# A change to a kernel

A Trainium2 kernel in raw Bass. Each change is traced through the code before it is run; then its result is given, and at the end why.

## The inputs

From the reference program:

~~~python
D_MODEL = 1024
BATCH = 1
SEQ = 256
DEPTH = 2
DEC_BATCH = 8
DEC_SEQ = 8
PAST_LEN = 2048
PAGE_SIZE = 128
BRANCH_W = D_MODEL
N_BRANCH = 3
D_FF = ((8 * D_MODEL // 3 + 127) // 128) * 128
CHUNK = 128
EPS = 1e-6
RET_HEADS = 8
RET_DK = BRANCH_W // RET_HEADS
RET_DV = BRANCH_W // RET_HEADS
RET_GN_EPS = 1e-5
ROPE_BASE = 10000.0
SSM_HEADDIM = 64
SSM_HEADS = BRANCH_W // SSM_HEADDIM
SSM_GROUPS = 2
SSM_STATE = 128
CONV_W = 4
CONV_DIM = BRANCH_W + 2 * SSM_GROUPS * SSM_STATE
RWKV_HEADDIM = 64
RWKV_HEADS = BRANCH_W // RWKV_HEADDIM
LORA_W = 64
LORA_A = 64
LORA_G = 128
RWKV_PROJ = 3 * BRANCH_W + LORA_W + LORA_A + LORA_G
RWKV_GN_EPS = 64e-5
N_MEM = 256
X_HEADS = 4
X_HEAD_DIM = D_MODEL // X_HEADS
RET_PROJ = 4 * BRANCH_W
SSM_PROJ = BRANCH_W + CONV_DIM + SSM_HEADS
GATE_PROJ = N_BRANCH * D_MODEL
PROJ = RET_PROJ + SSM_PROJ + RWKV_PROJ + GATE_PROJ
PROJ_SPLITS = [RET_PROJ, RET_PROJ + SSM_PROJ, RET_PROJ + SSM_PROJ + RWKV_PROJ]
~~~

The reference program's inputs, by name, type and shape:

~~~text
x_prompt: float32 [1, 256, 1024]
x_sample: float32 [8, 8, 1024]
mem_prompt: float32 [1, 256, 1024]
state_ret: float32 [2, 8, 8, 128, 128]
state_ssm: float32 [2, 8, 16, 64, 128]
state_conv: float32 [2, 8, 3, 1536]
state_rwkv: float32 [2, 8, 16, 64, 64]
state_shift: float32 [2, 8, 1, 3328]
cache_mem_k: float32 [2, 8, 256, 4, 256]
cache_mem_v: float32 [2, 8, 256, 4, 256]
ffa_norm: float32 [2, 1024]
ffa_w1: float32 [2, 1024, 2816]
ffa_w3: float32 [2, 1024, 2816]
ffa_w2: float32 [2, 2816, 1024]
mix_norm: float32 [2, 1024]
w_in: float32 [2, 1024, 13072]
ssm_conv_w: float32 [2, 4, 1536]
ssm_conv_b: float32 [2, 1536]
ssm_dt_bias: float32 [2, 16]
ssm_a_log: float32 [2, 16]
ssm_d: float32 [2, 16]
ssm_norm: float32 [2, 1024]
rwkv_mu: float32 [2, 3328]
rwkv_w0: float32 [2, 1024]
rwkv_w_w2: float32 [2, 64, 1024]
rwkv_a0: float32 [2, 1024]
rwkv_w_a2: float32 [2, 64, 1024]
rwkv_w_g2: float32 [2, 128, 1024]
rwkv_k_k: float32 [2, 1024]
rwkv_k_a: float32 [2, 1024]
rwkv_r_k: float32 [2, 16, 64]
rwkv_lnx_g: float32 [2, 1024]
rwkv_lnx_b: float32 [2, 1024]
w_branch: float32 [2, 3, 1024, 1024]
w_out: float32 [2, 1024, 1024]
xattn_norm: float32 [2, 1024]
mem_norm: float32 [2, 1024]
xattn_wq: float32 [2, 1024, 1024]
xattn_wk: float32 [2, 1024, 1024]
xattn_wv: float32 [2, 1024, 1024]
xattn_wo: float32 [2, 1024, 1024]
ffb_norm: float32 [2, 1024]
ffb_w1: float32 [2, 1024, 2816]
ffb_w3: float32 [2, 1024, 2816]
ffb_w2: float32 [2, 2816, 1024]
final_norm: float32 [1024]
~~~

## The kernel

This version passes the check below. Parts that the changes do not touch are left out, as marked.

~~~python
from contextlib import ExitStack, nullcontext
import math
import numpy as np
import concourse.bass as bass
from concourse import mybir
from concourse.alu_op_type import AluOpType as ALU
F32, F32R = mybir.dt.float32, mybir.dt.float32r
ACT = mybir.ActivationFunctionType
AX_X = mybir.AxisListType.X
P = 128
D = 1024
KT = D // P
L = 2
TP = 256
# ... lines 15 to 26 left out
NCH = TP // C64
LEVELS = 5
# ... lines 29 to 51 left out
AHEAD = 2
# ... lines 53 to 60 left out
RANK = {_p: _i for _i, _p in enumerate(SPLIT)}
# ... lines 62 to 67 left out
def constants():
# ... lines 69 to 91 left out
    for m in range(LEVELS + 1):
# ... lines 93 to 150 left out
    def mark(self, ins, marks, name):
        value = marks.hit(name)
        ins.then_inc(marks.sem, 1)
        self.eng.wait_ge(marks.sem, value)
# ... lines 155 to 165 left out
GROUPS = (0, 1)
# ... lines 167 to 169 left out
def two_ahead(first, then, n):
    return [(first, 0), (first, 1)] + [s for b in range(n) for s in ((then, b), (first, b + 2)) if s[1] < n]
def levels_of(c):
    return list(range(1, (SLEVELS if c == NCH else LEVELS) + 1))
def rwkv_steps(engine):
    out = []
    for c in range(NCH + 1):
# ... lines 177 to 183 stand in the diff
        for m in levels_of(c):
            add(("ux", m), "P")
            add(("y", m), "V")
            add(("xy", m), "P")
            add(("x", m), "V")
# ... lines 189 to 198 stand in the diff
        out += two_ahead("only", "updated", KT)
    if engine == "P":
        out += [("update", p) for p in range(KT)]
    return out
def ssd_steps(engine):
    out = {"P": ["tok"], "V": ["x", "u", "dt", "small", "tok", (0, "cumd")], "A": ["e", "ln", "exps", "negated"]}[engine]
    for tb in range(3):
# ... lines 206 to 210 left out
        if engine == "V":
            out += [(tb, "tr"), (tb, "xw")] + [(tb, "score", q) for q in range(4)] + [(tb, "y")]
            out += [(tb, "state"), (tb + 1, "cumd")] if tb < 2 else []
# ... lines 214 to 219 left out
    if engine == "V":
        out += ["gate", ("updated", 0), ("updated", 1), ("only", 2), ("updated", 2), ("updated", 3), ("only", 3),
                "done"] + [("updated", t) for t in range(4, NS)]
# ... lines 223 to 225 left out
def ret_steps(engine):
# ... lines 227 to 230 left out
    steps = [(tb, q) for tb in range(3) for q in range(2)]
    for m in range(6):
        out += [(*steps[m], "score")]
        out += [(*steps[m - 1], "out")] if 0 < m < 5 else []
# ... lines 235 to 260 left out
def build(nc, ins, outs):
    with ExitStack() as ctx:
# ... lines 263 to 274 left out
        omu = ctx.enter_context(nc.sbuf_tensor("omu", [P, RT], F32))
# ... lines 276 to 278 left out
        pendt = ctx.enter_context(nc.sbuf_tensor("chunk_decay", [P, KT * (NCH + NS)], F32))
        gp = ctx.enter_context(nc.psum_tensor("gemm_banks", [P, RING, 512], F32))
        mp = ctx.enter_context(nc.psum_tensor("mixer_banks", [P, 4, 512], F32))
        def bank(k):
            return mp[:, k, :] if k < 4 else gp[:, k - 4, :]
# ... lines 284 to 312 left out
        def head_rows(hh):
            return slice(64 * hh, 64 * hh + 64)
# ... lines 315 to 353 left out
        R = Region()
        mixed = R(RT, T)
        S = split(flat(mixed)[:, 24 * T:24 * T + KT * C64], KT, C64)
        AR = R(KT, NCH + 1, 2, C64)
        assert R.at >= FF_END
        Bt = R(KT, T)
# ... lines 360 to 367 stand in the diff
        r0 = Region(R.at)
        LW, Aa, E, E3 = [r0(KT, T) for _ in range(4)]
        Xc, XTc, Yc, RBc, RKc, Vc, Gc, SAc, YS, Lc, LkTc, Ktok, Btok = [R(KT, C64) for _ in range(13)]
        GSc = Lc
        samples_xy = Region(R.at - 13 * KT * C64)
        Vx, SAx = samples_xy(2, NS, C64), samples_xy(2, NS, C64)
        assert R.at <= AW - KT * T and r0.at <= AW - KT * T
        rw_g = rc
        pend, pends = split(pendt[:, 0:KT * NCH], KT, NCH), split(pendt[:, KT * NCH:], KT, NS)
        rr, kk_, vv = mixed[:, 0:8], mixed[:, 8:16], mixed[:, 16:24]
        wdad, gd = mixed[:, 24], mixed[:, 25]
        hsrc, hsize = {"rw": Bt}, {"rw": C64, "ret": P}
        def sample_state(b):
            return AR[:, :, b // 2, b % 2]
# ... lines 382 to 432 left out
        gated, own_act, own_dve = sem("gated"), sem("own_act"), sem("own_dve")
# ... lines 434 to 447 left out
        final_root, final_inv, final_done = (sem(f"final_{n}") for n in ("root", "inv", "done"))
# ... lines 449 to 464 left out
        rw = {e: marks(f"rwkv_{n}", rwkv_steps(e)) for e, n in (("P", "products"), ("V", "vector"), ("A", "copies"))}
# ... lines 466 to 472 left out
        ss = {e: marks(f"ssd_{n}", ssd_steps(e)) for e, n in (("P", "products"), ("V", "vector"), ("A", "scalar"))}
        rt = {e: marks(f"ret_{n}", ret_steps(e)) for e, n in (("P", "products"), ("V", "vector"), ("A", "scalar"))}
        gate_open = marks("gate_sigmoids", [0, 1, 2])
        at = {e: marks(f"att_{n}", att_steps(e)) for e, n in (("P", "products"), ("V", "vector"), ("A", "scalar"))}
# ... lines 477 to 504 left out
        def _(sp):
            sp.dma_start(x, ins["x"]).then_inc(x_here, 16)
            sp.dma_start(const[:], ins["const"]).then_inc(x_here, 16)
            def load(layer, slot, src, at, wait):
# ... lines 509 to 511 left out
                sp.dma_start(ring[:, slot, 0:n], src[layer, at]).then_inc(w_here[slot], 16)
# ... lines 513 to 515 left out
            with sp.Fori(0, L) as layer:
                at8 = at2 = 0
                filled = []
                for name, count in SEGS:
                    src, at0 = (ins["w2"], at2) if name in ("ffa2", "ffb2") else (ins["w"], at8)
# ... lines 521 to 526 left out
                    done = 0
                    if b == 0:
                        for c in range(RING):
                            load(layer, c, src, c, None)
                        done = RING
# ... lines 532 to 560 left out
        def _(pool):
            def save(dst, src):
                pool.dma_start(dst, src).then_inc(dma["stored"][0], 16)
# ... lines 564 to 576 left out
            with pool.Fori(0, L) as l:
# ... lines 578 to 582 left out
                pool.memset(bd, 0.0).then_inc(blocks_zeroed, 1)
# ... lines 584 to 594 left out
                for g in GROUPS:
                    pool.wait_ge(rw["V"].sem, rw["V"].value[(NCH - 1, "done", g)])
# ... lines 597 to 599 left out
                pool.wait_ge(rw["V"].sem, rw["V"].value[("updated", KT - 1)])
# ... lines 601 to 610 left out
                pool.wait_ge(hn_v.sem, hn_v.value[("rw", "done")])
# ... lines 612 to 620 left out
                pool.wait_ge(ss["V"].sem, ss["V"].value[(1, "state")])
                n += save(outs["p_ssm"][l], sst)
                for t, b in enumerate(IN_PAIRS):
                    if t == NS // 2:
                        pool.wait_ge(ss["V"].sem, ss["V"].value["done"])
                        pool.dma_start(outs["ssd"], rb).then_inc(dma["ssd_stored"][0], 16)
                    pool.wait_ge(ss["V"].sem, ss["V"].value[("updated", t)])
# ... lines 628 to 635 left out
                pool.wait_ge(rt["V"].sem, rt["V"].value[(1, 1, "out")])
                n += save(outs["p_ret"][l], Sp)
                for j in range(4):
                    if j == 1:
                        for s in range(STAGES):
                            pool.wait_ge(fill_stored[s], 16 * (FILLED // STAGES))
                        pool.wait_ge(hn_v.sem, hn_v.value[("ret", "done")])
# ... lines 643 to 646 left out
                    pool.wait_ge(rt["V"].sem, rt["V"].value[("update", j)])
# ... lines 648 to 670 left out
                pool.wait_ge(at["P"].sem, at["P"].value[("v", 1)])
# ... lines 672 to 677 left out
                    pool.wait_ge(at["P"].sem, at["P"].value[("s", 2 * NX + b - 6)])
                    load_k(b)
                for b in (5, 6, 7):
                    pool.wait_ge(at["P"].sem, at["P"].value[("o", 2 * NX + b - 5)])
# ... lines 682 to 689 left out
        def _(pe):
            mm, tr = nc.tensor.matmul, nc.tensor.transpose
            def projection(seg, n=T, tag=None):
                b, count = BASE[seg], dict(SEGS)[seg]
                def chunk(s, c, first):
                    pe.wait_ge(weights_high, c + (RANK[b] + 1))
                    pe.wait_ge(psum_free, c + (b + 1))
                    slot, dst = (RANK[b] + s) % AHEAD, gp[:, s, 0:n]
# ... lines 698 to 752 left out
            def fill(seg, count):
                for c in range(filled[seg], filled[seg] + count):
# ... lines 755 to 762 left out
                    slot, dst = RANK[pos] % AHEAD, fill_bank(seg, c)
# ... lines 764 to 777 left out
            def second_ff(seg):
                b, g0 = BASE[seg], gate_base[seg]
                for c in range(FT):
# ... lines 781 to 783 left out
                    for j, i, k in here:
# ... lines 785 to 788 left out
                        dst, w = gp[:, i % RING, 0:T], slice(j * P, (j + 1) * P)
                        mm(dst, w_high[:, slot, w], act_high[:, k], start=(k == 0), stop=False)
                        mm(dst, w_high[:, slot, w], act_low[:, k], start=False, stop=False)
                    pe.wait_ge(weights_split, RANK[b] + c + 1)
                    for j, i, k in here:
                        dst, w = gp[:, i % RING, 0:T], slice(j * P, (j + 1) * P)
                        ins_ = mm(dst, w_low[:, slot, w], act_high[:, k], start=False, stop=(k == FT - 1))
# ... lines 796 to 802 left out
            def sums(marks_, name, table, src, n=T, waits=(), at_=0):
                for m, v in waits:
                    pe.wait_ge(m, v)
                for k in range(KT):
                    ins_ = mm(mp[:, at_, 0:n], table, src(k), start=(k == 0), stop=(k == KT - 1))
# ... lines 808 to 815 left out
            def need(m, name):
                pe.wait_ge(m.sem, m.value[name])
            def lora(i):
# ... lines 819 to 823 left out
                c = slice(i * P, (i + 1) * P)
# ... lines 825 to 836 left out
            def tile_sums(marks_, name, table, src):
                for k in range(5):
                    ins_ = mm(bank(k), table, flat(src)[:, 512 * k:512 * k + 512], start=True, stop=True)
                hit(ins_, marks_, name)
            def gate_chunks(start, end):
                for c in range(start, end):
# ... lines 843 to 845 left out
                    slot, dst = RANK[pos] % AHEAD, gate_bank(c)
                    for k in range(KT):
                        w = slice(k * P, (k + 1) * P)
                        mm(dst, w_high[:, slot, w], in_high[:, k], start=(k == 0), stop=False)
                        mm(dst, w_high[:, slot, w], in_low[:, k], start=False, stop=False)
                    pe.wait_ge(weights_split, RANK[pos] + 1)
                    for k in range(KT):
                        w = slice(k * P, (k + 1) * P)
                        ins_ = mm(dst, w_low[:, slot, w], in_high[:, k], start=False, stop=(k == KT - 1))
# ... lines 855 to 857 left out
            def headnorm(tag, src, sq, table):
                tile_sums(hn_p, (tag, "mean"), K(table), src)
# ... lines 860 to 862 left out
            def rwkv():
# ... lines 864 to 867 left out
                fill("fill_rwkv", PREP_FILLS - 2)
                need(pre_v, "done")
                V, A, M = rw["V"], rw["A"], rw["P"]
                i2 = K("ident2")
                def heads(dst, w, src, start=True, stop=True):
                    for hh in range(2):
# ... lines 874 to 879 stand in the diff
                        for p in range(4 * g, 4 * g + 4):
                            q = p - 4 * g
                            ins_ = f(p, q)
                        hit(ins_, M, (c, name, g))
                    def view(g, k, lo, n=C64):
# ... lines 885 to 917 stand in the diff
                            each_pair(g, ("xy", m), xy)
                    if c == NCH:
                        arrived(pe, layer, "rwkv_states_here")
                        for g in GROUPS:
                            need(V, (c, ("x", SLEVELS), g))
                            def read(p, q):
                                for b in SAMPLES:
                                    for hh in range(2):
                                        r_ = head_rows(hh)
                                        ins_ = mm(split(view(g, 2, 0, 128)[r_, q], 2, C64)[:, :, b * SL:(b + 1) * SL],
                                                  sample_state(b)[r_, p], AR[r_, p, c, :, b * SL:(b + 1) * SL],
# ... lines 929 to 959 stand in the diff
                    need(V, ("only", p))
                    if p >= 2:
                        need(V, ("updated", p - 2))
                    st = bank(1 + 4 * (p % 2))[:, 0:512]
                    mm(st, Ktokbd[:, p], Vx[:, p % 2].rearrange("p a b -> p (a b)"), start=True, stop=False)
                    hit(mm(st, Btokbd[:, p], SAx[:, p % 2].rearrange("p a b -> p (a b)"), start=False, stop=True),
                        M, ("update", p))
                need(V, ("updated", KT - 1))
                headnorm("rw", Bt, E, "bones")
                fill("fill_rwkv", 4)
                need(hn_v, ("rw", "tail"))
            def ssd():
                V, A, M = ss["V"], ss["A"], ss["P"]
                def turn(tb):
                    c0, n = TBS[tb]
                    tc = slice(c0, c0 + n)
# ... lines 976 to 988 left out
                def cum(tb, q):
                    c0, n = TBS[tb]
                    if q < 2:
                        need(V, (tb, "cumd"))
                        need(A, "negated") if tb == 0 else need(V, (tb - 1, "state"))
# ... lines 994 to 1008 left out
                def read(tb):
# ... lines 1010 to 1014 left out
                    for g in range(2):
# ... lines 1016 to 1018 left out
                        else:
                            for b in IN_PAIRS:
                                rows = slice(32 * (b // 4), 32 * (b // 4) + 32)
# ... lines 1022 to 1039 left out
                def sample_update(j):
# ... lines 1041 to 1045 left out
                    for g in range(2):
                        for h in range(2):
                            rows = slice(32 * h, 32 * h + 32)
# ... lines 1049 to 1091 left out
            def retention():
# ... lines 1093 to 1104 left out
                steps = [(tb, q) for tb in range(3) for q in range(2)]
# ... lines 1106 to 1115 left out
                def out(m):
# ... lines 1117 to 1121 left out
                    for j in range(4):
                        hd = 4 * q + j
                        o = bank(2 + m % 2)[:, j * n:(j + 1) * n]
                        vt = vtk[0:n, tb, hd * P:(hd + 1) * P]
# ... lines 1126 to 1238 left out
                for name, u in att_steps("P"):
# ... lines 1240 to 1274 left out
        def _(act_):
            A_ = Engine(act_, own_act)
            f = nc.scalar.activation
            def need(m, name):
                act_.wait_ge(m.sem, m.value[name])
# ... lines 1280 to 1282 left out
            def weights(i, unit, pos):
# ... lines 1284 to 1287 left out
                f(w_high[:, slot], ring[:, s, 0:D], ACT.Copy).then_inc(weights_high, 1)
# ... lines 1289 to 1311 left out
            def silus(seg):
                b, g0 = BASE[seg], gate_base[seg]
                def silu(i, c):
# ... lines 1315 to 1319 left out
                    f(act_high[:, i * 2 + c // 2, :], act[:, i * 2 + c // 2, :], ACT.Copy).then_inc(acts_high, 1)
# ... lines 1321 to 1337 left out
            def fill(seg, count):
                for c in range(filled[seg], filled[seg] + count):
# ... lines 1340 to 1343 left out
                    f(stage[:, i % STAGES], fill_bank(seg, c), ACT.Copy).then_inc(psum_free, 1)
                    weights(0, RING, pos + AHEAD)
                filled[seg] += count
            def rwkv_columns():
                b = BASE["rwkv"]
                nc.scalar.preload_act_table_set("sigmoid_and_others")
                def gates(i):
# ... lines 1351 to 1353 left out
                    A_(f(rw_g[:, i], bank(2)[:, 0:T], ACT.Copy))
                    A_.mark(f(gain[:, i], Aa[:, i], ACT.Identity, bias=one_less[:, i:i + 1], scale=PR("k_a", i)), lora_act, i)
                def keys(i):
                    act_.wait_ge(psum_free, RING + b + 3 + i)
                    A_(f(Bt[:, i], kk_[:, i], ACT.Copy, scale=PR("k_k", i)))
                    square = f(E3[:, i], kk_[:, i], ACT.Square, scale=PR("k_k", i))
                    A_.mark(square, pre_a, ("squares", i // 4)) if i % 4 == 3 else A_(square)
                for c in range(RT):
# ... lines 1362 to 1370 left out
                    if c == 16:
                        nc.scalar.preload_act_table_set("exp_and_others")
                        need(pre_v, "c")
                        A_.mark(f(E, LW, ACT.Exp, scale=-math.exp(-0.5)), pre_a, "e")
                    if c == 17:
                        A_.mark(f(LW, LW, ACT.Exp, scale=math.exp(-0.5)), pre_a, "e3")
                        nc.scalar.preload_act_table_set("natural_log")
                    if c == 19:
                        need(pre_v, ("kkmax", 1))
                        A_(f(E3, E3, ACT.Ln, scale=float(1 << 20)))
                    if c == 20:
                        nc.scalar.preload_act_table_set("exp_and_others")
                        A_.mark(f(E3, E3, ACT.Exp, bias=K("eps")[:, 3:4], scale=-0.5), pre_a, "norms")
# ... lines 1384 to 1386 left out
            def gate_copy(c):
# ... lines 1388 to 1390 left out
                f(gates[0][:, c], gate_bank(c), ACT.Copy).then_inc(psum_free, 1)
            def rw_headnorm(sq, root, eps):
# ... lines 1393 to 1397 left out
                (b0, b1), (r0_, r1_) = sum_spans(), spans(root)
                A_(f(r0_, b0, ACT.Ln, bias=eps, scale=1.0 / hsize["rw"]))
                A_(f(r1_, b1, ACT.Ln, bias=eps, scale=1.0 / hsize["rw"]))
                A_(f(b0, r0_, ACT.Exp, scale=-0.5))
                A_.mark(f(b1, r1_, ACT.Exp, scale=-0.5), hn_a, ("rw", "root"))
                fill("fill_rwkv", 4)
            def ret_headnorm(sq, root, eps):
# ... lines 1405 to 1414 left out
                (b0, b1), (r0_, r1_) = sum_spans(), spans(root)
                A_(f(r1_, b1, ACT.Ln, bias=eps, scale=1.0 / hsize["ret"]))
                A_.mark(f(r0_, b0, ACT.Ln, bias=eps, scale=1.0 / hsize["ret"]), hn_a, ("ret", "logs"))
                A_.mark(f(root, root, ACT.Exp, scale=-0.5), hn_a, ("ret", "root"))
# ... lines 1419 to 1422 left out
                    if c + 2 < KT + AHEAD:
                        gate_weights(c + 2)
            def rwkv():
                fill("fill_rwkv", PREP_FILLS - 4)
                need(pre_v, "done")
                act_.wait_ge(blocks_zeroed, 1)
# ... lines 1429 to 1461 stand in the diff
                b = BASE["ssm"]
                silus_at = {4: (0,), 5: (1, 2), 6: (3,), **{c: (c - 2,) for c in range(7, 13)}, 13: (11,)}
                silus_at[6] = (3, 4)
                silus_at[7] = (5,)
                for c in range(AHEAD):
                    weights(0, RING, b + AHEAD + c)
                need(hn_v, ("rw", "done"))
# ... lines 1469 to 1473 left out
                for c in range(1 + CB):
# ... lines 1475 to 1480 left out
                    else:
# ... lines 1482 to 1484 left out
                        A_(f(new_p[:, i], here[:, TP - 3:TP], ACT.Copy))
                        A_(f(new_s[:, i], in_samples(here)[:, :, SL - 3:SL], ACT.Copy))
                        A_.mark(f(filtered[:, i % 4], here[:, 0:T], ACT.Identity, bias=PR("conv_b", i), scale=PR("conv_w", 3 * CB + i)),
                                cv_first, i)
                    if c == 1:
                        need(V, "x")
                        f(dts[0:16, 4], dts[0:16, 3], ACT.Exp, scale=-1.0)
# ... lines 1492 to 1504 left out
            def ssd():
                V, A, M = ss["V"], ss["A"], ss["P"]
                need(cv_v, CB - 1)
                A_.mark(f(cumd[32:48], each(K("ident", 32, 48)[:, 32:48], P), ACT.Copy, scale=-1.0), A, "negated")
                fill("fill_ssd", 1)
                for tb, (c0, n) in enumerate(TBS):
                    fill("fill_ssd", 1)
                    for q in range(4):
                        if q == 2:
                            need(V, (tb, "tr"))
                            A_.mark(f(btok[0:n], bank(2)[0:n, 0:2 * P].rearrange("p (a b) -> p a b", b=P), ACT.Copy), A, (tb, "tr"))
# ... lines 1516 to 1519 left out
                        A_(f(s, here, ACT.Relu, scale=-1.0))
                        A_.mark(f(s, s, ACT.Exp, scale=-1.0), A, (tb, "exp", q))
# ... lines 1522 to 1533 left out
            def retention():
# ... lines 1535 to 1538 left out
                for tb, (c0, n) in enumerate(TBS):
                    need(M, ("tr", tb))
                    A_(f(vtk[0:n, tb, 0:512], bank(6)[0:n, 0:512], ACT.Copy))
                    A_.mark(f(vtk[0:n, tb, 512:1024], bank(7)[0:n, 0:512], ACT.Copy), A, ("tr", tb))
# ... lines 1543 to 1545 left out
            def attention():
                V, A, M = at["V"], at["A"], at["P"]
                for name, u in att_steps("A"):
                    if name == "v":
                        need(M, ("v", u))
                        A_(f(vtok[:, u, 0:512], bank(0)[:, 0:512], ACT.Copy))
                        A_.mark(f(vtok[:, u, 512:1024], bank(1)[:, 0:512], ACT.Copy), A, ("v", u))
# ... lines 1553 to 1622 left out
            f(nroot, mp[:, 0, 0:T], ACT.Ln, bias=K("eps")[:, 0:1], scale=1.0 / D).then_inc(final_root, 1)
            act_.wait_ge(final_root, 1)
            f(ninv, nroot, ACT.Exp, scale=-0.5).then_inc(final_inv, 1)
        @block.vector
        def _(dve):
            V_ = Engine(dve, own_dve)
            tt, ts, stt = nc.vector.tensor_tensor, nc.vector.tensor_scalar, nc.vector.scalar_tensor_tensor
            copy = nc.vector.tensor_copy
            def need(m, name):
                dve.wait_ge(m.sem, m.value[name])
# ... lines 1633 to 1660 left out
            def evacuate(seg, body, step=1, count=None, start=0, split_chunk=weights):
# ... lines 1662 to 1664 left out
                def work(i, c):
                    dve.wait_ge(chunk_done, i * RING + (b + c + step))
                    body((b + c) % RING, i * (RING // step) + c // step).then_inc(psum_free, step)
# ... lines 1668 to 1711 left out
            def rotate(s, i):
                cur, dst, swapped = gp[:, s, 0:T], qkvg[:, i, :], turned[:, s % 2]
# ... lines 1714 to 1717 left out
            def mix_tokens(s, i):
                dst, mu, om = mixed[:, i, :], PR("mu", i), omu[:, i:i + 1]
                cur = gp[:, s, 0:T]
                V_(ts(dst, cur, om, None, ALU.mult))
                V_(stt(dst[:, 1:TP], cur[:, 0:TP - 1], mu, dst[:, 1:TP], ALU.mult, ALU.add))
                d2, c2 = (v[:, TP:T].rearrange("p (b t) -> p b t", t=SL) for v in (dst, cur))
                V_(stt(d2[:, :, 1:SL], c2[:, :, 0:SL - 1], mu, d2[:, :, 1:SL], ALU.mult, ALU.add))
                V_(stt(d2[:, :, 0], c2[:, :, 0], om, sh_in[:, i, :], ALU.mult, ALU.add))
                return ts(sh_out[:, i, :], cur[:, TP - 1:T:SL], 1.0, None, ALU.mult)
# ... lines 1727 to 1741 left out
            def centre(tag, src, n):
                need(hn_p, (tag, "mean"))
                (b0, b1), (v0, v1) = sum_spans(), spans(src)
                V_(stt(v0, b0, -1.0 / n, v0, ALU.mult, ALU.add))
                V_.mark(stt(v1, b1, -1.0 / n, v1, ALU.mult, ALU.add), hn_v, (tag, "centred"))
            def prepare_rwkv(c):
                (b0, b1), (r0_, r1_), (v0, v1) = sum_spans(), spans(rr), spans(vv)
                if c in (16, 18):
                    half = (c - 16) // 2
                    need(pre_p, ("kkss", half))
                    V_.mark(ts(E3[:, 4 * half:4 * half + 4], mp[:, 0:4, 0:T], 1e-24, None, ALU.max), pre_v, ("kkmax", half))
                if c == 16:
                    need(pre_a, ("squares", 1))
                    V_(tt(kk_, kk_, gain, ALU.mult))
                if c == 17:
                    need(pre_a, "e")
                    V_(tt(AR[:, :, :, 1], chunks64(rr), chunks64(E), ALU.mult))
# ... lines 1759 to 1761 left out
                if c == 21:
                    need(pre_a, "norms")
                    V_(tt(Bt, Bt, E3, ALU.mult))
                if c == 22:
                    for i in range(KT):
                        ins_ = stt(E3[:, i], rr[:, i], PR("r_k", i), kk_[:, i], ALU.mult, ALU.mult)
                        V_(ins_) if i < KT - 1 else V_.mark(ins_, pre_v, "rk")
                if c == 23:
                    ar0, kkc, ec = AR[:, :, 0:NCH, 0], chunks64(Bt[:, :, 0:TP]), chunks64(E[:, :, 0:TP])
                    V_(tt(ar0[:, :, :, 1:C64], kkc[:, :, :, 1:C64], ec[:, :, :, 0:C64 - 1], ALU.mult))
                    V_(copy(ar0[:, :, :, 0], kkc[:, :, :, 0]))
                    V_(copy(pend, ec[:, :, :, C64 - 1]))
                if c == 24:
                    ar0 = AR[:, :, NCH, 0].rearrange("p a (b t) -> p a b t", t=SL)
                    kkc, ec = (v[:, :, TP:T].rearrange("p a (b t) -> p a b t", t=SL) for v in (Bt, E))
                    V_(tt(ar0[:, :, :, 1:SL], kkc[:, :, :, 1:SL], ec[:, :, :, 0:SL - 1], ALU.mult))
                    V_(copy(ar0[:, :, :, 0], kkc[:, :, :, 0]))
                    V_(copy(pends, ec[:, :, :, SL - 1]))
                    V_(tt(kk_, kk_, LW, ALU.mult))
                if c == RT - 1:
                    V_.mark(tt(Bt, Bt, Aa, ALU.mult), pre_v, "mixed")
                    need(pre_p, "rks")
                    V_(tt(r0_, b0, v0, ALU.mult))
                    V_.mark(tt(r1_, b1, v1, ALU.mult), pre_v, "bonus")
                    arrived(dve, layer, "x_stored")
                    arrived(dve, layer, "shift_stored")
            def rwkv():
                V, A, M = rw["V"], rw["A"], rw["P"]
                V_.mark(nc.vector.memset(S, 0.0), pre_v, "done")
                for i in range(KT):
                    V_(stt(rr[:, i], rr[:, i], PR("lnx_b", i), rw_g[:, i], ALU.add, ALU.mult))
                for i in range(KT):
                    V_(ts(rw_g[:, i], rw_g[:, i], PR("lnx_g", i), None, ALU.mult))
                dve.wait_ge(blocks_zeroed, 1)
                for c in range(NCH + 1):
                    tc = slice(c * C64, (c + 1) * C64)
                    pre = "s_" if c == NCH else ""
                    lv = levels_of(c)
                    def bv(g, k, lo, n=C64):
                        return bank(4 * g + k)[:, lo:lo + 4 * n].rearrange("p (a b) -> p a b", b=n)
                    def start_x(g):
                        gs = slice(4 * g, 4 * g + 4)
                        need(M, (c, "products", g))
                        V_(tt(Xc[:, gs], bv(g, 0, 0, 128)[:, :, 0:64], rep(K("nm0"), 4), ALU.mult))
                        V_(tt(Lc[:, gs], bv(g, 2, 0), rep(K(pre + "lo"), 4), ALU.mult))
                        V_.mark(tt(Xc[:, gs], Xc[:, gs], rep(K("ident2"), 4), ALU.add), V, (c, "masked", g))
# ... lines 1808 to 1814 stand in the diff
                        V_(tt(RBc[:, gs], bv(g, 0, 0, 128)[:, :, 64:128], rep(K(pre + "nupi"), 4), ALU.mult))
                    def mask_rk(g):
                        gs = slice(4 * g, 4 * g + 4)
                        V_(tt(RKc[:, gs], bv(g, 1, 0, 128)[:, :, 64:128], rep(K(pre + "upi"), 4), ALU.mult))
                    def mask_lk(g):
                        gs = slice(4 * g, 4 * g + 4)
                        V_(tt(LkTc[:, gs], bv(g, 1, 0, 128)[:, :, 0:64], rep(K(pre + "up"), 4), ALU.mult))
                    def y(m, g):
                        gs = slice(4 * g, 4 * g + 4)
                        need(M, (c, ("ux", m), g))
                        V_.mark(tt(Yc[:, gs], bv(g, 3, 0), rep(K(f"nm{m}"), 4), ALU.mult), V, (c, ("y", m), g))
                    def x(m, g):
                        gs = slice(4 * g, 4 * g + 4)
                        need(M, (c, ("xy", m), g))
                        if m < lv[-1]:
                            V_(tt(XTc[:, gs], XTc[:, gs], bv(g, 2, 256), ALU.add))
# ... lines 1831 to 1839 stand in the diff
                    y(1, 1)
# ... lines 1841 to 1857 stand in the diff
                        x(4, 1)
                        y(5, 0)
                        y(5, 1)
# ... lines 1861 to 1866 stand in the diff
                        for g in GROUPS:
                            need(M, (c, "read", g))
# ... lines 1869 to 1894 stand in the diff
                    need(M, ("update", p))
                    sp_ = AR[:, p, 0:NCH].rearrange("p a b c -> p (a b) c")
                    V_(tt(sp_, sp_, bank(1 + 4 * (p % 2)).rearrange("p (a b) -> p a b", b=C64), ALU.add))
                    V_.mark(tt(sp_, sp_, each(pends[:, p], C64), ALU.mult), V, ("updated", p))
                    if p + 2 < KT:
                        only(p + 2)
                centre("rw", Bt, C64)
                need(hn_a, ("rw", "sq"))
                V_(tt(LW, Bt, rw_g, ALU.mult))
                need(hn_a, ("rw", "root"))
                (b0, b1), (v0, v1) = sum_spans(), spans(LW)
                V_.mark(tt(v1, b1, v1, ALU.mult), hn_v, ("rw", "tail"))
                V_(tt(v0, b0, v0, ALU.mult))
                V_.mark(tt(rc, LW, rr, ALU.add), hn_v, ("rw", "done"))
# ... lines 1909 to 1928 left out
            def ssm_columns():
# ... lines 1930 to 1936 left out
                V_(ts(D_(2), D_(1), 0.0, None, ALU.max))
                V_(ts(D_(3), D_(1), -1.0, None, ALU.mult))
# ... lines 1939 to 1941 left out
                V_.mark(ts(D_(5), D_(4), 1.0, None, ALU.add), V, "u")
                convolve(1)
                need(A, "ln")
                V_(ts(D_(5), D_(5), 1.0, 1e-30, ALU.subtract, ALU.add))
# ... lines 1946 to 1950 left out
                V_(ts(D_(2), D_(1), dts[0:16, 9, 0:1], -1.0, ALU.mult, ALU.mult))
# ... lines 1952 to 1958 left out
                V_(copy(one_cum[32:48], D_(0)))
# ... lines 1960 to 1969 left out
            def ssd():
# ... lines 1971 to 1978 left out
                def only(j):
                    if j >= 2:
                        need(M, ("update", j - 2))
                    V_.mark(ts(bm[0:64, j % 2], btok[0:64], K("own4", 0, 64)[:, j:j + 1], None, ALU.mult), V, ("only", j))
# ... lines 1983 to 2059 left out
            def retention():
# ... lines 2061 to 2074 left out
                steps = [(tb, q) for tb in range(3) for q in range(2)]
# ... lines 2076 to 2084 left out
                def out(m):
# ... lines 2086 to 2094 left out
                    st = bank(4 + m % 2)[:, 0:4 * P].rearrange("p (a b) -> p a b", b=P)
# ... lines 2096 to 2167 left out
                for name, u in att_steps("V"):
# ... lines 2169 to 2252 left out
def kernel(**inputs):
# ... lines 2254 to 2271 left out
    for name in ("ffa_norm", "mix_norm", "xattn_norm", "ffb_norm", "mem_norm", "ssm_norm", "k_k", "k_a", "r_k",
                 "lnx_g", "lnx_b", "w0", "a0", "mu", "conv_w", "conv_b", "final_norm", "ssm_d"):
        a, n = PF[name]
        src = {"final_norm": lambda: np.tile(g["final_norm"][None], (L, 1)),
# ... lines 2276 to 2305 left out
    ins = {k[3:]: nc.dram_tensor(k, v.shape, F32, kind="ExternalInput").ap() for k, v in arrays.items()}
# ... lines 2307 to 2323 left out
~~~

## The check

Each version is built for the chip and then run in the instruction-level simulator with its race detector on. The run must end, and the outputs must be finite and agree with the reference within bounds. A version can fail by a data race, a semaphore race, a deadlock, NaN or inf, wrong values, a read of memory that it has not written, or a refusal by the build. The simulator fills memory that was never written with NaN and refuses most reads of bytes that still belong to an earlier tile. The race detector takes semaphore waits and drains, with what follows from them, as order. Queue order serves between TensorE's matmuls and transposes, except in the row-tile case below; on another engine it does not order a compute instruction's write after an earlier compute instruction's read, whatever the distance. It also counts as data races, when nothing orders them, two engines on one PSUM bank and 32-partition quadrant, reads included; two matmuls from different row tiles of one tiling mode into one bank and quadrant; and two Pool instructions in which different Q7 cores both read or both write the same 16 partitions, the cores being counted from each operand's start partition. A wait on an engine's compute instruction covers its earlier compute instructions. Most reads of SBUF or PSUM bytes last written under another tensor's name are refused, padding included.

## Change 1, to the kernel above

~~~diff
--- before.py
+++ after.py
@@ -177,7 +177,6 @@
         def add(name, eng):
             if eng == engine:
                 out.extend((c, name, g) for g in GROUPS)
-        add("diagonals", "A")
         add("products", "P")
         add("masked", "V")
         add("tokens", "A")
@@ -189,10 +188,13 @@
         if c == NCH:
             add("read", "P")
             add("reads", "V")
+        add("early", "A")
+        if c == NCH:
+            add("cross", "P")
         add("rhs", "P")
         add("g", "V")
         add("solve", "P")
-        add("sa", "V")
+        add("sa", "A")
         add("out", "P")
         add("done", "V")
     if engine == "V":
@@ -360,8 +362,7 @@
         bd = R(3, KT, 2 * C64)
         assert R.at + FT * T <= X0
         act_high = nc.alloc_sbuf_tensor_at("act_high", [P, FT, T], F32R, offset=arena_at + 4 * R.at)
-        Bbd, Kbd, Ktokbd = [bd[:, k] for k in range(3)]
-        Btokbd = Kbd
+        Btokbd, Ktokbd = bd[:, 0], bd[:, 2]
         lora_w = split(arena[:, RT * T:RT * T + 2 * D], 2, D)
         gain = split(arena[:, RT * T + 2 * D:RT * T + 2 * D + KT * T], KT, T)
         assert RT * T + 2 * D + KT * T <= RT * T + KT * (NCH + 1) * 2 * C64
@@ -874,6 +875,11 @@
                         r_ = head_rows(hh)
                         ins_ = mm(dst[r_], w[r_], src[r_], start=start, stop=stop)
                     return ins_
+                def crossed(dst, w, src):
+                    for hh in range(2):
+                        r_ = head_rows(hh)
+                        ins_ = mm(dst[head_rows(1 - hh)], w[r_], src[r_], start=True, stop=True)
+                    return ins_
                 for c in range(NCH + 1):
                     tc = slice(c * C64, (c + 1) * C64)
                     def each_pair(g, name, f):
@@ -885,33 +891,47 @@
                         return bank(4 * g + k)[:, lo:lo + 4 * n].rearrange("p (a b) -> p a b", b=n)
                     for g in GROUPS:
                         if c:
-                            need(V, (c - 1, "sa", g))
+                            need(A, (c - 1, "sa", g))
                         elif g:
                             fill_evacuated("fill_rwkv")
                         for q in range(4):
                             p = 4 * g + q
                             heads(view(g, 2, 0)[:, q], AR[:, p, c, 0], Bt[:, p, tc])
-                            heads(view(g, 3, 0)[:, q], Bt[:, p, tc], i2)
-                            heads(view(g, 2, 256)[:, q], vv[:, p, tc], i2)
-                            heads(view(g, 3, 256)[:, q], kk_[:, p, tc], i2)
-                        need(A, (c, "diagonals", g))
+                            crossed(view(g, 3, 0)[:, q], vv[:, p, tc], i2)
+                            heads(view(g, 2, 256)[:, q], Bt[:, p, tc], i2)
+                            crossed(view(g, 3, 256)[:, q], kk_[:, p, tc], i2)
                         if c:
                             need(V, (c - 1, "done", g))
                         def products(p, q):
                             ar = AR[:, p, c].rearrange("p a b -> p (a b)")
-                            mm(view(g, 0, 0, 128)[:, q], Bbd[:, p], ar, start=True, stop=True)
-                            return mm(view(g, 1, 0, 128)[:, q], Kbd[:, p], ar, start=True, stop=True)
+                            heads(view(g, 0, 0, 128)[:, q], Bt[:, p, tc], ar)
+                            return crossed(view(g, 1, 0, 128)[:, q], kk_[:, p, tc], ar)
                         each_pair(g, "products", products)
+                    def early(g, p, q, steps):
+                        for step in steps:
+                            if step == "g":
+                                ins_ = crossed(view(g, 3, 256)[:, q], LkTc[:, p], Vc[:, p])
+                            if step == "y":
+                                ins_ = crossed(view(g, 1, 0)[:, q], Vc[:, p], RKc[:, p])
+                            if step == "state":
+                                ins_ = crossed(view(g, 0, 0)[:, q], Ktok[:, p], Vc[:, p])
+                        return ins_
                     for m in levels_of(c):
                         for g in GROUPS:
                             if m == 1:
                                 need(A, (c, "tokens", g))
+                            if (m, g) == (5, 0):
+                                need(A, (c, "early", 0))
                             need(V, (c, "masked", g) if m == 1 else (c, ("x", m - 1), g))
                             each_pair(g, ("ux", m), lambda p, q: heads(view(g, 3, 0)[:, q], Lc[:, p], Xc[:, p]))
                         for g in GROUPS:
                             need(V, (c, ("y", m), g))
                             def xy(p, q):
                                 ins_ = heads(view(g, 2, 0)[:, q], XTc[:, p], Yc[:, p])
+                                if (m, g) == (4, 0):
+                                    early(g, p, q, ("g", "y"))
+                                if (m, g) == (5, 1):
+                                    ins_ = early(g, p, q, ("g", "y"))
                                 if m < levels_of(c)[-1]:
                                     ins_ = heads(view(g, 2, 256)[:, q], Yc[:, p], XTc[:, p])
                                 return ins_
@@ -929,31 +949,34 @@
                                                   start=True, stop=True)
                                 return ins_
                             each_pair(g, "read", read)
+                    if c == NCH:
+                        for g in GROUPS:
+                            need(V, (c, "reads", g))
+                            each_pair(g, "cross", lambda p, q: early(g, p, q, ("g", "y")))
                     for g in GROUPS:
-                        need(V, (c, "reads", g) if c == NCH else (c, ("x", LEVELS), g))
+                        if c < NCH:
+                            need(V, (c, ("x", LEVELS), g))
+                        need(A, (c, "early", g))
                         def rhs(p, q):
                             d = view(g, 3, 0)[:, q]
                             if c == NCH:
-                                heads(d, GSc[:, p], i2, stop=False)
-                            else:
-                                heads(d, AR[:, p, c, 0], S[:, p], stop=False)
-                            return heads(d, LkTc[:, p], Vc[:, p], start=False)
+                                return heads(d, GSc[:, p], i2)
+                            ins_ = heads(d, AR[:, p, c, 0], S[:, p])
+                            early(g, p, q, ("state",))
+                            return ins_
                         each_pair(g, "rhs", rhs)
                     for g in GROUPS:
                         need(V, (c, "g", g))
                         each_pair(g, "solve", lambda p, q: heads(view(g, 2, 0)[:, q], Xc[:, p], Gc[:, p]))
                     for g in GROUPS:
-                        need(V, (c, "sa", g))
+                        need(A, (c, "sa", g))
                         def out(p, q):
-                            y = view(g, 0, 0)[:, q]
+                            y = view(g, 1, 256)[:, q]
                             if c < NCH:
                                 heads(y, S[:, p], AR[:, p, c, 1], stop=False)
-                            heads(y, Vc[:, p], RKc[:, p], start=(c == NCH), stop=False)
-                            ins_ = heads(y, SAc[:, p], RBc[:, p], start=False)
+                            ins_ = heads(y, SAc[:, p], RBc[:, p], start=(c == NCH))
                             if c < NCH:
-                                st = view(g, 1, 0)[:, q]
-                                heads(st, Ktok[:, p], Vc[:, p], stop=False)
-                                ins_ = heads(st, Btok[:, p], SAc[:, p], start=False)
+                                ins_ = heads(view(g, 0, 256)[:, q], Btok[:, p], SAc[:, p])
                             return ins_
                         each_pair(g, "out", out)
                 for p in range(KT):
@@ -1429,33 +1452,33 @@
                 V, A, M = rw["V"], rw["A"], rw["P"]
                 for c in range(NCH + 1):
                     tc = slice(c * C64, (c + 1) * C64)
-                    def halves(dst, src, g, marked=None, scale=1.0):
-                        for hh in range(2):
-                            r_ = slice(64 * hh, 64 * hh + 64)
-                            ins_ = f(dst[r_, 4 * g:4 * g + 4, r_], src[r_], ACT.Copy, scale=scale)
-                            if marked and hh:
-                                A_.mark(ins_, A, marked)
-                            else:
-                                A_(ins_)
-                    for g in GROUPS:
-                        if c:
-                            need(M, (c - 1, "products", g))
-                        gs = slice(4 * g, 4 * g + 4)
-                        halves(Bbd, Bt[:, gs, tc], g)
-                        halves(Kbd, kk_[:, gs, tc], g, (c, "diagonals", g))
                     if c == 0:
                         fill("fill_rwkv", 4)
                     for g in GROUPS:
                         need(M, (c, "products", g))
                         gs = slice(4 * g, 4 * g + 4)
                         b3 = bank(4 * g + 3)
-                        kt, bt = (b3[:, a:a + 256].rearrange("p (a b) -> p a b", b=64) for a in (256, 0))
+                        vt, kt = (b3[:, a:a + 256].rearrange("p (a b) -> p a b", b=64) for a in (0, 256))
+                        A_(f(Vc[:, gs], vt, ACT.Copy))
                         if c < NCH:
-                            A_(f(Ktok[:, gs], kt, ACT.Copy))
-                            A_.mark(f(Btok[:, gs], bt, ACT.Copy, scale=-1.0), A, (c, "tokens", g))
+                            A_.mark(f(Ktok[:, gs], kt, ACT.Copy), A, (c, "tokens", g))
                         else:
-                            halves(Ktokbd, kt, g)
-                            halves(Btokbd, bt, g, (c, "tokens", g), scale=-1.0)
+                            A_(f(Ktokbd[0:64, gs, 64:128], kt[0:64], ACT.Copy))
+                            A_.mark(f(Ktokbd[64:128, gs, 0:64], kt[64:128], ACT.Copy), A, (c, "tokens", g))
+                    for g in GROUPS:
+                        gs = slice(4 * g, 4 * g + 4)
+                        b3, b1 = (bank(4 * g + k)[:, a:a + 256].rearrange("p (a b) -> p a b", b=64) for k, a in ((3, 256), (1, 0)))
+                        if c < NCH:
+                            need(M, (c, ("xy", 4 + g), g))
+                            A_(f(Gc[:, gs], b3, ACT.Copy))
+                            A_.mark(f(Bt[:, gs, tc], b1, ACT.Copy), A, (c, "early", g))
+                        else:
+                            need(M, (c, "cross", g))
+                            A_.mark(f(Gc[:, gs], b3, ACT.Copy), A, (c, "early", g))
+                    for g in GROUPS:
+                        need(M, (c, "solve", g))
+                        sa = bank(4 * g + 2)[:, 0:256].rearrange("p (a b) -> p a b", b=64)
+                        A_.mark(f(SAc[:, 4 * g:4 * g + 4], sa, ACT.Copy), A, (c, "sa", g))
                 rw_headnorm(E, E3, K("eps")[:, 2:3])
             def ssm_columns():
                 V, A = ss["V"], ss["A"]
@@ -1808,7 +1831,13 @@
                     def start_xt(g):
                         gs = slice(4 * g, 4 * g + 4)
                         V_(tt(XTc[:, gs], bv(g, 2, 0), rep(K("nm0t"), 4), ALU.mult))
-                        V_(copy(Vc[:, gs], bv(g, 2, 256)))
+                        bt = bv(g, 2, 256)
+                        if c < NCH:
+                            V_(ts(Btok[:, gs], bt, -1.0, None, ALU.mult))
+                        else:
+                            for hh in range(2):
+                                r_ = head_rows(hh)
+                                V_(ts(Btokbd[r_, gs, r_], bt[r_], -1.0, None, ALU.mult))
                         V_(tt(XTc[:, gs], XTc[:, gs], rep(K("ident2"), 4), ALU.add))
                     def mask_rb(g):
                         gs = slice(4 * g, 4 * g + 4)
@@ -1831,9 +1860,6 @@
                         V_.mark(tt(Xc[:, gs], Xc[:, gs], bv(g, 2, 0), ALU.add), V, (c, ("x", m), g))
                     start_x(0)
                     start_xt(0)
-                    mask_rb(0)
-                    mask_rk(0)
-                    mask_lk(0)
                     start_x(1)
                     y(1, 0)
                     start_xt(1)
@@ -1841,17 +1867,20 @@
                     x(1, 0)
                     x(1, 1)
                     y(2, 0)
+                    mask_rb(0)
                     y(2, 1)
-                    mask_rb(1)
+                    mask_rk(0)
                     x(2, 0)
                     x(2, 1)
                     if c < NCH:
                         y(3, 0)
+                        mask_lk(0)
                         y(3, 1)
-                        mask_rk(1)
+                        mask_rb(1)
                         x(3, 0)
                         x(3, 1)
                         y(4, 0)
+                        mask_rk(1)
                         y(4, 1)
                         mask_lk(1)
                         x(4, 0)
@@ -1861,6 +1890,8 @@
                         x(5, 0)
                         x(5, 1)
                     else:
+                        mask_lk(0)
+                        mask_rb(1)
                         mask_rk(1)
                         mask_lk(1)
                     if c == NCH:
@@ -1869,26 +1900,31 @@
                             rd = bv(g, 2, 0, 128)
                             V_(copy(YS[:, 4 * g:4 * g + 4], rd[:, :, 64:128]))
                             V_.mark(copy(GSc[:, 4 * g:4 * g + 4], rd[:, :, 0:64]), V, (c, "reads", g))
+                    if c == NCH:
+                        for g in GROUPS:
+                            gs = slice(4 * g, 4 * g + 4)
+                            need(M, (c, "cross", g))
+                            V_(tt(YS[:, gs], YS[:, gs], bv(g, 1, 0), ALU.add))
                     for g in GROUPS:
                         need(M, (c, "rhs", g))
-                        V_.mark(copy(Gc[:, 4 * g:4 * g + 4], bv(g, 3, 0)), V, (c, "g", g))
-                    for g in GROUPS:
-                        need(M, (c, "solve", g))
-                        V_.mark(copy(SAc[:, 4 * g:4 * g + 4], bv(g, 2, 0)), V, (c, "sa", g))
+                        need(A, (c, "early", g))
+                        V_.mark(tt(Gc[:, 4 * g:4 * g + 4], Gc[:, 4 * g:4 * g + 4], bv(g, 3, 0), ALU.add), V, (c, "g", g))
                     for g in GROUPS:
                         gs = slice(4 * g, 4 * g + 4)
                         need(M, (c, "out", g))
                         if c < NCH:
-                            V_(copy(Bt[:, gs, tc], bv(g, 0, 0)))
-                            V_(tt(S[:, gs], S[:, gs], bv(g, 1, 0), ALU.add))
+                            V_(tt(S[:, gs], S[:, gs], bv(g, 0, 256), ALU.add))
+                            V_(tt(Bt[:, gs, tc], Bt[:, gs, tc], bv(g, 1, 256), ALU.add))
+                            V_(tt(S[:, gs], S[:, gs], bv(g, 0, 0), ALU.add))
                             V_.mark(tt(S[:, gs], S[:, gs], each(pend[:, gs, c], C64), ALU.mult), V, (c, "done", g))
                         else:
-                            V_.mark(tt(Bt[:, gs, tc], YS[:, gs], bv(g, 0, 0), ALU.add), V, (c, "done", g))
+                            V_.mark(tt(Bt[:, gs, tc], YS[:, gs], bv(g, 1, 256), ALU.add), V, (c, "done", g))
                 def only(p):
                     if p >= 2:
                         need(M, ("update", p - 2))
                     V_(tt(Vx[:, p % 2], rep(Vc[:, p], NS), each(K("seqcol"), C64), ALU.mult))
                     V_.mark(tt(SAx[:, p % 2], rep(SAc[:, p], NS), each(K("seqcol"), C64), ALU.mult), V, ("only", p))
+                need(A, (NCH, "sa", GROUPS[-1]))
                 only(0)
                 only(1)
                 for p in range(KT):
~~~

### Trace

1. The hunks, in order.
- H1, H2 (`rwkv_steps`): drop ("diagonals", A); add ("early", A) and ("cross", P, c = NCH only); "sa" moves from V to A.
- H3: `Bbd` and `Kbd` go; `Btokbd` = `bd[:, 0]`, `Ktokbd` = `bd[:, 2]`.
- H4: `crossed` reads operand rows of head hh and writes PSUM rows of head 1-hh.
- H5 (PE): the bank 2 and 3 prelude is rearranged; products use `heads` into bank 0 and `crossed` into bank 1; `early` writes bank 3 [256:512], bank 1 [0:256], bank 0 [0:256]; new wait (c,"early",0) at ux(5,0).
- H6 (PE): "cross"; rhs and out are split; out writes bank 1 [256:512] and bank 0 [256:512].
- H7 (ACT): copies `Vc`, `Ktok`, `Gc`, `Bt`, `SAc`.
- H8 to H12 (DVE): `Btok` from bank 2; masks moved; additions replace copies.
Banks below are 4g+k. TP/C64 gives NCH = 4.

2. Mark order. ACT per chunk: tokens, early, sa, which matches the list. PE: products, ux/xy, read, cross, rhs, solve, out, which matches. DVE: masked, y/x, reads, g, done, which matches. `mark` at lines 151 to 154 waits on its own increment. The body of `V_` and `A_` is left out.

3. Is there a cycle? ACT early(0) needs xy(4,0), and PE ux(5,0) needs early(0): PE has already passed xy(4,0). ACT early(1) needs xy(5,1), and PE rhs(1) follows it. ACT sa needs solve, which needs V "g", which needs rhs and early. For c = 4, early needs cross, which needs reads. All waits point backwards in program order, so no cycle forms.

4. Row tiles. The Trainium skill, PSUM, states that different row tiles may not write one bank and quadrant together. `heads` maps rows 0-63 to partitions 0-63; `crossed` maps rows 0-63 to partitions 64-127. One bank taking both kinds unordered would race.
- Prelude: bank 2 takes only `heads`, bank 3 only `crossed`. Products: bank 0 `heads`, bank 1 `crossed`.
- Bank 3, ux(1,g) (`heads`) after the prelude: `need(A, (c, "tokens", g))` follows products(g).
- Bank 3, xy(4,0) early (`crossed`) after ux(4,0): y(4,0) waited on ux(4,0). ux(5,0) after it: `need(A, (c, "early", 0))`.
- xy(5,1) early after ux(5,1): covered by y(5,1). rhs(1) after it: early(1).
- rhs: `heads` into bank 3, `crossed` into bank 0. The products of bank 0 completed long before, via masked.
- out: `heads` into banks 1 and 0, after sa, solve, "g" and rhs.
- Next prelude, bank 3 `crossed` after rhs `heads`: sa(c-1,g) covers rhs. Next products follow done(c-1,g).
Each switch of kind has a semaphore between.

5. Two engines on bank 0 (g). DVE reads it in start_x and mask_rb. mask_rb(0) precedes x(2,0), and mask_rb(1) precedes x(3,0). PE overwrites [0:256] in rhs after x(5,g). The final DVE reads follow out(g) and precede done.

6. Bank 1 (g). For c < 4, mask_rk(0) precedes x(2,0) and mask_lk(0) precedes y(3,1); PE early at xy(4,0) waits y(4,0), later than both. mask_rk(1) and mask_lk(1) precede x(4,0), and the overwrite is at xy(5,1) after y(5,1). These marks also order `LkTc` and `RKc` before their matmul reads. ACT reads [0:256] at early(g); PE out writes [256:512] after sa(g), later on ACT. For c = 4 the masks precede reads(0), and cross(0) needs reads(0). DVE then reads `bv(g, 1, 0)` after cross(g), and out(g) follows "g". ACT reads only bank 3 there.

7. Bank 2 (g). start_xt(0) reads both halves before y(1,0), and start_xt(1) precedes y(1,1), which the printed context places next; xy(1,g) waits y(1,g). ACT reads it at sa(g) after solve(g); the last DVE read x(5,g) precedes "g". The next prelude waits sa(c-1,g). For c = 4, the read copies end at reads(g), before solve.

8. Bank 3 (g). ACT tokens precede ux(1,g), hence y(1,g). ACT early(0) reads [256:512] after xy(4,0); DVE y(4,0) came before and y(5,0) comes after ux(5,0). For g = 1, ACT reads after xy(5,1), and DVE reads again at "g" after `need(A, (c, "early", g))`. Next prelude: DVE "g" read, solve, sa. No overlap remains.

9. SBUF write after read.
- `Vc`, `Ktok` (ACT, after products(c,g)): products needed done(c-1,g), which covers out and all earlier matmuls.
- `Gc` (ACT early): solve(c-1) is covered likewise; DVE's earlier write preceded it.
- `Bt[:, gs, tc]` (ACT early): last PE reads are in the prelude and products of c. DVE adds after "g".
- `SAc`: out(c-1) completed; DVE reads it in `only` after `need(A, (NCH, "sa", GROUPS[-1]))`, which also covers `Vc`.
- `Btok`: start_xt(g) follows masked(g), hence products(c,g).
- `GSc` aliases `Lc`: reads(g) follows read(g), after ux.
- `S`: rhs and out read it, and DVE updates after out(g). The chained `S` updates rely on `V_`, left out.
- `Vx`, `SAx` overlay `Xc` to `RKc`, written after done(4,1).

10. `bd`. ACT and DVE both wait `blocks_zeroed`. With "diagonals" gone, `bd[:, 0]` is written only on its diagonal blocks and `bd[:, 2]` only on its off-diagonal blocks, at c = 4; the memset per layer supplies the rest. The removed wait on products(c-1) guarded only `Bbd` and `Kbd`.

11. Accumulation bits. The Trainium skill, PSUM, says a first matmul clears bits over the bank on the quadrants written. In out for c < 4, q runs 0 to 3: start into y, then accumulate into the same y before q+1 starts; the bank 0 matmul between is another bank. Clearing bits leaves [0:256] data intact. All other matmuls in the changed lines are single groups.

12. Values. `crossed` prelude puts V and K tokens of head h at rows 1-h. Crossed products put K·A and K·R of head h at rows 1-h, so `LkTc`, `RKc`, `Vc`, `Ktok` agree. `early` reads rows r holding head 1-r and writes rows 1-r, the natural place. So G = Lk·V + A·S, y = V·RK + S·R + SA·RB, state = Ktok·V + Btok·SA, as before. For the update, `Ktokbd[0:64, gs, 64:128]` holds head 1, as do `Vx` rows 0-63, and columns 64:128 land on output partitions 64-127. The masks and `seqcol` must be the same in both 64-row halves; `constants` is left out, though `rep(K(...))` serves both heads alike. The sign of `Btok` is kept.

13. Legality. `crossed` uses tile row 64·hh and column 64·(1-hh), matching operand and output starts, which the Trainium skill, TensorE: Matmul & The Clock Gate, requires. Each DVE op has one PSUM input. SBUF use is unchanged.

14. Weighing. No printed line leaves an access unordered, and the head swap cancels. The riskiest new access is `heads` into bank 3 at ux(5,0) after the crossed early product and ACT's read, closed by `need(A, (c, "early", 0))`. The forecast is a pass.

Verdict before the run: it passes the check (chance of passing: 82 in 100).

### Result

The version passed the check. It also gave the right result on a Trainium2 chip.

## Why change 1 passed

A near version failed with a data race:

~~~text
PsumBankConflict: PSUM bank conflict (core 0): PE WRITE(mixer_banks) and the earlier DVE READ(mixer_banks) both use PSUM bank 5, partitions 0-31, and nothing orders them: the earlier instruction is DVE instruction #585 and engine PE is only synchronized with DVE instructions through #584.
Prior Instruction I-13546 : DVE TensorTensor wait:S[rwkv_vector]>=118 out=[dt.float32@arena_set+23168:[[34952, 128], [1, 256]]] in=[dt.float32@arena_set+23168:[[34952, 128], [1, 256]], dt.float32@mixer_banks_set+512:[[2048, 128], [1, 256]]] op=AluOpType.add  update:S[own_dve]++1
[cut]
~~~

From that version to this one:

~~~diff
--- before.py
+++ after.py
@@ -1901,12 +1901,13 @@
                             V_(copy(YS[:, 4 * g:4 * g + 4], rd[:, :, 64:128]))
                             V_.mark(copy(GSc[:, 4 * g:4 * g + 4], rd[:, :, 0:64]), V, (c, "reads", g))
+                    if c == NCH:
+                        for g in GROUPS:
+                            gs = slice(4 * g, 4 * g + 4)
+                            need(M, (c, "cross", g))
+                            V_(tt(YS[:, gs], YS[:, gs], bv(g, 1, 0), ALU.add))
                     for g in GROUPS:
                         need(M, (c, "rhs", g))
                         need(A, (c, "early", g))
                         V_.mark(tt(Gc[:, 4 * g:4 * g + 4], Gc[:, 4 * g:4 * g + 4], bv(g, 3, 0), ALU.add), V, (c, "g", g))
-                    if c == NCH:
-                        for g in GROUPS:
-                            gs = slice(4 * g, 4 * g + 4)
-                            V_(tt(YS[:, gs], YS[:, gs], bv(g, 1, 0), ALU.add))
                     for g in GROUPS:
                         gs = slice(4 * g, 4 * g + 4)
~~~

The weakest place is bank 4g+1 at `c == NCH`. The change gives it two new uses: `cross` writes `view(g, 1, 0)`, which VectorE adds into `YS`, and `out` writes `view(g, 1, 256)`.

The Trainium skill, PSUM, states that two engines on one bank and quadrant collide even at disjoint columns. The message applies the same rule.

In the near version `V_(tt(YS[:, gs], YS[:, gs], bv(g, 1, 0), ALU.add))` stood after both "g" marks and carried no mark. TensorE reaches `out` through `need(V, (c, "g", g))` and `need(A, (c, "sa", g))`, so it learns of VectorE only up to the "g" marks.

The read is at `mixer_banks_set+512`, the start of `mp[:, 1, :]`, which is `bank(1)`, so g = 0; the message's 5 numbers the PSUM bank and is not the k of `bank(k)`, since `bank(5)` lies in `gemm_banks`. The prior instruction I-13546 is an in-place add of 256 columns from `mixer_banks`, updating only `own_dve`. That fits the `YS` add. The PE write is cut from the message and is likely `heads(y, SAc[:, p], RBc[:, p], start=(c == NCH))`.

The passing version puts both adds before the "g" marks, and a wait on a compute instruction covers that engine's earlier compute instructions, so `solve` and `out` follow the reads. `need(M, (c, "cross", g))` orders each read after the write that fills it. Before the change VectorE read bank 1 at `c == NCH` only in the masks, ahead of "reads". The near version on a chip: not run.

The trace in hindsight. Step 6 decided it: "DVE then reads `bv(g, 1, 0)` after cross(g), and out(g) follows "g"" is the order that the near version lacked. Step 14 ranked ux(5,0) on bank 3 as riskiest; the near run points to bank 1 at c = 4.

Step 9 is false in one detail: `Vx` and `SAx` hold 2·NS·C64 = 1024 columns each, since NS·C64 fills the 512 columns of `st`, and so they overlay the four 512-column buffers `Xc` to `RBc`, not `RKc`. Its conclusion stands, because these writes still come after done(4,1).

Steps 2 and 9 rested on the left-out bodies of `V_` and `A_`; step 1 took C64 = 64 from use; step 12 rested on the left-out `constants`. The pass with the race detector on settles the chained `S` updates for the check. The correct values, in the simulator and on the chip, settle that the masks and `seqcol` serve the swapped heads.

To carry over. When a change makes two engines share a PSUM bank at different columns, check that each new read of the bank is issued before a mark that the next TensorE writer of that bank waits on, directly or through a chain. An unmarked read placed after the last such mark is unordered.
